# A change to a kernel

A Trainium2 kernel in raw Bass. Each change is traced through the code before it is run; then its result is given, and at the end why.

## The inputs

From the reference program:

~~~python
D_MODEL = 2048
BATCH = 1
SEQ = 512
DEPTH = 1
D_MIX = D_MODEL
W_POOL = D_MIX // 4
W_CONV = D_MIX // 4
W_DSA = D_MIX // 4
W_NSA = D_MIX - W_POOL - W_CONV - W_DSA
HEAD_DIM = 128
POOL_WINDOWS = (2, 4, 8, 16)
N_POOL_GROUPS = len(POOL_WINDOWS)
POOL_GROUP = W_POOL // N_POOL_GROUPS
CONV_WIDTH = 31
DSA_HEADS = W_DSA // HEAD_DIM
IDX_HEADS = 8
IDX_DIM = 64
DSA_TOPK_MAX = 256
NSA_HEADS = W_NSA // HEAD_DIM
NSA_CMP_BLOCK = 32
NSA_CMP_STRIDE = 16
NSA_SEL_BLOCK = 64
NSA_SEL_TOPK = 16
NSA_WINDOW = 512
Q_BLOCK = 128
D_FF = ((8 * D_MODEL + 3 * 256 - 1) // (3 * 256)) * 256
DN_ALPHA = (2 * DEPTH) ** 0.25
DN_BETA = (8 * DEPTH) ** -0.25
ATTN_SCALE = HEAD_DIM ** -0.5
IDX_SCALE = (IDX_HEADS * IDX_DIM) ** -0.5
IN_SIZES = (
    W_POOL,
    W_CONV, W_CONV,
    W_DSA, HEAD_DIM, HEAD_DIM,
    IDX_HEADS * IDX_DIM, IDX_DIM, IDX_HEADS,
    W_NSA,
    HEAD_DIM, HEAD_DIM,
    HEAD_DIM, HEAD_DIM,
    HEAD_DIM, HEAD_DIM,
    NSA_HEADS * 3,
)
def setup_inputs(seed: int = 0) -> dict:
    key = jax.random.key(seed)
    ks = jax.random.split(key, 24)
    L = DEPTH
    def nrm(k, shape, scale):
        return jax.random.normal(k, shape, jnp.float32) * scale
    return {
        'x': nrm(ks[0], (BATCH, SEQ, D_MODEL), 1.0),
        'w_in': nrm(ks[1], (L, D_MODEL, D_IN), D_MODEL ** -0.5),
        'w_out': nrm(ks[2], (L, D_MIX, D_MODEL), D_MIX ** -0.5 * DN_BETA),
        'pool_w': nrm(ks[3], (L, N_POOL_GROUPS, POOL_GROUP, POOL_GROUP), POOL_GROUP ** -0.5),
        'pool_scale': 1.0 + nrm(ks[4], (L, W_POOL), 0.1),
        'conv_w': nrm(ks[5], (L, CONV_WIDTH, W_CONV), CONV_WIDTH ** -0.5),
        'conv_b': nrm(ks[6], (L, W_CONV), 0.02),
        'conv_ln_g': 1.0 + nrm(ks[7], (L, W_CONV), 0.05),
        'conv_ln_b': nrm(ks[8], (L, W_CONV), 0.02),
        'conv_pw_w': nrm(ks[9], (L, W_CONV, W_CONV), W_CONV ** -0.5),
        'conv_pw_b': nrm(ks[10], (L, W_CONV), 0.02),
        'cmp_pos_k': nrm(ks[11], (L, NSA_CMP_BLOCK, HEAD_DIM), 0.1),
        'cmp_pos_v': nrm(ks[12], (L, NSA_CMP_BLOCK, HEAD_DIM), 0.1),
        'cmp_k_w1': nrm(ks[13], (L, NSA_CMP_BLOCK * HEAD_DIM, HEAD_DIM), (NSA_CMP_BLOCK * HEAD_DIM) ** -0.5),
        'cmp_k_w2': nrm(ks[14], (L, HEAD_DIM, HEAD_DIM), HEAD_DIM ** -0.5),
        'cmp_v_w1': nrm(ks[15], (L, NSA_CMP_BLOCK * HEAD_DIM, HEAD_DIM), (NSA_CMP_BLOCK * HEAD_DIM) ** -0.5),
        'cmp_v_w2': nrm(ks[16], (L, HEAD_DIM, HEAD_DIM), HEAD_DIM ** -0.5),
        'ln1_g': 1.0 + nrm(ks[17], (L, D_MODEL), 0.05),
        'ln1_b': nrm(ks[18], (L, D_MODEL), 0.02),
        'ln2_g': 1.0 + nrm(ks[19], (L, D_MODEL), 0.05),
        'ln2_b': nrm(ks[20], (L, D_MODEL), 0.02),
        'w_gate_up': nrm(ks[21], (L, D_MODEL, 2 * D_FF), D_MODEL ** -0.5),
        'w_down': nrm(ks[22], (L, D_FF, D_MODEL), D_FF ** -0.5 * DN_BETA),
    }
def setup_inputs(seed=0):
    import zlib
    import numpy as np
    out = dict(_drawn_inputs(seed))
    spreads = {}
    factors = {'conv_b': 8.0,
     'conv_ln_g': 6.256,
     'conv_ln_b': 24.303,
     'conv_pw_b': 8.0,
     'cmp_pos_k': 8.0,
     'cmp_pos_v': 7.445,
     'cmp_k_w1': 4.116,
     'cmp_k_w2': 4.119,
     'ln1_b': 2.731,
     'ln2_b': 2.875,
     'pool_scale': 3.813}
    for name, (base, spread) in spreads.items():
        noise = np.random.default_rng([zlib.crc32(name.encode()), seed]).standard_normal(out[name].shape)
        drawn = base * np.exp(spread * noise) if base else spread * noise
        out[name] = jnp.asarray(drawn.astype(out[name].dtype))
    for name, factor in factors.items():
        out[name] = (out[name] * factor).astype(out[name].dtype)
    return out
~~~

## The kernel

This version passes the check below. Parts that the changes do not touch are left out, as marked.

~~~python
from collections import namedtuple
from contextlib import ExitStack
import numpy as np
import concourse.bass as bass
from concourse import mybir
F32 = mybir.dt.float32
F32R = mybir.dt.float32r
ALU = mybir.AluOpType
ACT = mybir.ActivationFunctionType
AX = mybir.AxisListType
P = 128
SEQ = 512
# ... lines 13 to 15 left out
D_FF = 5632
# ... lines 17 to 21 left out
N_CMP = (SEQ - CMP_BLOCK) // CMP_STRIDE + 1
N_COL = N_CMP + 1
COL_TILES = P // N_COL
ALPHA = 2.0 ** 0.25
LN_EPS = 1e-5
ATTN_SCALE = float(P) ** -0.5
IDX_SCALE = float(IDX_HEADS * IDX_DIM) ** -0.5
SLOPES_DSA = [2.0 ** -(2 * h + 1) for h in range(HEADS)]
SLOPES_NSA = [2.0 ** -(2 * h + 2) for h in range(HEADS)]
MASKED = -1e30
PICKED = -3e38
SLAB = 2048
C_POOL, C_A, C_G, C_DQ, C_IQ, C_IK, C_NQ, C_NG = 0, 512, 1024, 1536, 2304, 2816, 2888, 4168
W_IKW, W_NG = IDX_DIM + IDX_HEADS, 3 * HEADS
W_PARTS = ((0, 0, 4), (1, 0, 4), (0, 4, 8), (1, 4, 8), (0, 8, KT), (1, 8, KT))
X_PARTS = ((0, 2), (2, 4), (4, 8), (8, 12), (12, KT))
FIRST_LOADS = (("w", 0), ("x", 0), ("w", 1), ("x", 1), ("w", 2), ("w", 3), ("x", 2), ("w", 4), ("w", 5), ("x", 3), ("x", 4))
N_IDX, N_IKWG, N_CONV, N_POOL, N_QKV = 0, 4, 5, 13, 17
N_IN = 33
N_OUT = 16
FF_CHUNKS = D_FF // P
FF_GROUPS = FF_CHUNKS // 4
S_IQ, S_IKWG, S_CONV, S_SPARE, S_POOL, S_DQ, S_DK, S_DV, S_NQ = 0, 4, 5, 9, 10, 14, 18, 19, 20
S_CK, S_CV, S_SK, S_SV, S_WK, S_WV = 24, 25, 26, 27, 28, 29
N_SLOTS = 30
CONV_OUT = [S_SPARE, S_CONV, S_CONV + 1, S_CONV + 2]
CONV_BANKS = [2, 3, 4, 5]
VEC_ROWS = CONV_WIDTH + 5
V_CB, V_LG, V_LB, V_PB, V_PS = range(CONV_WIDTH, VEC_ROWS)
UNITS = [(S_DQ + h, S_DK, S_DV, SLOPES_DSA[h]) for h in range(HEADS)]
for _h in range(HEADS):
    UNITS += [(S_NQ + _h, S_SK, S_SV, SLOPES_NSA[_h]), (S_NQ + _h, S_WK, S_WV, SLOPES_NSA[_h])]
N_UNITS = len(UNITS)
N_TILES = N_UNITS * TT
SLAB_OF = {S_POOL + g: N_POOL + g for g in range(4)}
SLAB_OF.update({S_DQ + s: N_QKV + s for s in range(16)})
T_SLOTS = [S_IQ, S_IQ + 1, S_IQ + 2, S_IQ + 3, S_IKWG, S_CONV + 3, S_CONV, S_CONV + 1]
RING = len(T_SLOTS)
EARLY = 6
TURN_LAG = EARLY
WEIGH_LAG = TURN_LAG + 2
OUT_LAG = WEIGH_LAG + 1
LO_LAG = OUT_LAG + 1
X1_BANKS = [0, 1, 2, 3, 4, 5, 0, 1, 2, 3, 6, 7, 0, 1, 2, 3]
PE_BLOCKS = 2
SEL_OFF = [None, 0, 2 * P, 5 * P]
# ... lines 68 to 74 stand in the diff
PIECES = 7
LOWS = 12
Unit = namedtuple("Unit", "u q par m k")
def ff_units():
    kinds = []
    for g in range(FF_GROUPS - 1):
        kinds += [(4 * g, None), (4 * g + 1, None), (4 * g + 2, None), (None, 2 * g), (None, 2 * g + 1), (4 * g + 3, None)]
    kinds += [(FF_CHUNKS - 4, None), (FF_CHUNKS - 3, None)]
    return [Unit(u, PIECES * u, u % 2, m, k) for u, (m, k) in enumerate(kinds)]
FF_UNITS = ff_units()
TAIL_Q = PIECES * len(FF_UNITS)
N_DOWN = 2 * (FF_GROUPS - 1)
def low_count(m, part):
    last = m // 4 == FF_GROUPS - 1
    first = {"a12": 5, "a22": 6, "s21": 7, "s4": 8}[part]
    return LOWS * (m // 4) + first + (m % 4) * (2 if last else 4)
def head_of(u):
    return u if u < HEADS else HEADS + (u - HEADS) // 2
def closes_head(u):
    return u < HEADS or (u - HEADS) % 2 == 1
def build(nc, x, x_t, w_in, w_out, pool_w, pool_scale, conv_w, conv_b, conv_ln_g, conv_ln_b, conv_pw_w,
          conv_pw_b, cmp_pos_k, cmp_pos_v, cmp_k_w1, cmp_k_w2, cmp_v_w1, cmp_v_w2, ln1_g, ln1_b,
          ln2_g, ln2_b, w_gate_up, w_down, out):
    with ExitStack() as ctx:
        def sb(name, shape, dt=F32, where=ctx):
            return where.enter_context(nc.sbuf_tensor(name, shape, dt))
        def sem(name):
            return ctx.enter_context(nc.semaphore(name))
        psum = ctx.enter_context(nc.psum_tensor("psum", [P, 8, SEQ], F32))
        eps = sb("eps", [P, 1])
        std = sb("std", [P, TT])
        w_room = sb("w_room", [P, 4 * SLAB + P + SHIFT], F32R)
        w_hi, w_lo = (w_room[:, SHIFT + at:SHIFT + at + 2 * SLAB].rearrange("p (s n) -> p s n", s=2)
                      for at in (0, 2 * SLAB + P))
# ... lines 109 to 114 stand in the diff
                return sb(name, shape, F32, mixing)
            proj = sbm("proj", [P, N_SLOTS, SEQ])
            dist = sbm("dist", [P, SEQ])
            sel = sbm("sel", [P, 9 * P])
            pt = sbm("pt", [P, 2, 13 * P])
            blk = sbm("blk", [P, 2, CMP_BLOCK * CMP_BLOCK])
            cmp_p = sbm("cmp_p", [P, 16 * N_COL])
            vecs = sbm("vecs", [P, 4, VEC_ROWS])
            pos = sbm("pos", [P, 2 * CMP_BLOCK])
            iwg = sbm("iwg", [P, TT, W_IKW + W_NG])
            cmp_dist = sbm("cmp_dist", [P, TT * N_COL])
            cmp_kT = sbm("cmp_kT", [P, N_COL])
            cmp_h = sbm("cmp_h", [P, 2, N_COL])
            cmp_v = sbm("cmp_v", [P, P])
            ident_sum = sbm("ident_sum", [P, N_COL])
            w2 = sbm("w2", [P, 2, P])
            inv_count = sbm("inv_count", [P, 16])
            top8 = sbm("top8", [P, 8])
            row_max = sbm("row_max", [P, RING])
            neg_max = sbm("neg_max", [P, RING])
            row_sum = sbm("row_sum", [P, RING])
            row_inv = sbm("row_inv", [P, RING])
            cmp_m = sbm("cmp_m", [P, 16])
            cmp_r = sbm("cmp_r", [P, 16])
            v1_room = sbm("v1_room", [P, SLAB])
            ident = sbm("ident", [P, P])
        feed = ExitStack()
        feed_ctx = ctx.enter_context(feed)
        acc_scope = ExitStack()
        with acc_scope:
            acc = sb("acc", [P, TT, D_MODEL], F32, acc_scope)
        nat = sb("nat", [P, 2, SEQ], F32, feed)
        hs4 = sb("hs4", [P, 2, 2, HALF_TOKS], F32R, feed)
# ... lines 148 to 154 stand in the diff
        h01 = sb("h01", [P, 2, 2, SEQ], F32R, feed)
        a11_scope = ExitStack()
        with a11_scope:
            a11 = sb("a11", [P, KT // 2, HALF_TOKS], F32, a11_scope)
        h23 = sb("h23", [P, 2, 2, SEQ], F32R, feed)
        a2_scope = ExitStack()
        with a2_scope:
            below_s1 = sb("below_s1", [P, SHIFT], F32, a2_scope)
            s1 = sb("s1", [P, KT // 2, HALF_TOKS], F32, a2_scope)
            below_a2 = sb("below_a2", [P, SLAB], F32, a2_scope)
            a21 = sb("a21", [P, KT // 2, HALF_TOKS], F32, a2_scope)
            a22 = sb("a22", [P, KT // 2, HALF_TOKS], F32, a2_scope)
        x_room = sb("x_room", [P, 4 * SLAB + SHIFT], F32R, feed)
        xs_1, xs_2 = (x_room[:, SHIFT + at:SHIFT + at + 2 * SLAB].rearrange("p (a k n) -> p a k n", a=2, n=HALF_TOKS)
                      for at in (0, 2 * SLAB))
        first_norm = ExitStack()
        with first_norm:
            ln1_gain = sb("ln1_gain", [P, D_MODEL], F32, first_norm)
            ln1_bias = sb("ln1_bias", [P, D_MODEL], F32, first_norm)
        s4_scope = ExitStack()
        with s4_scope:
            xs_4 = sb("xs_4", [P, 2, KT // 2, HALF_TOKS], F32R, s4_scope)
        ln2_gain = sb("ln2_gain", [P, D_MODEL], F32, feed)
        ln2_bias = sb("ln2_bias", [P, D_MODEL], F32, feed)
        tail_sums = sb("tail_sums", [P, TT - 1, 4], F32, feed)
        minus_mean = sb("minus_mean", [P, TT - 1], F32, feed)
        square_sum = sb("square_sum", [P, TT - 1], F32, feed)
        gains, biases = (ln1_gain, ln2_gain), (ln1_bias, ln2_bias)
        x_raw = proj[:, 0:KT, :]
        vec_nat = sel[0:VEC_ROWS, 0:SEQ]
        pos_nat = sel[0:2 * CMP_BLOCK, SEQ:SEQ + P]
        later = cmp_p[:, 0:P]
        ones = cmp_p[:, P:2 * P]
        ik_high = blk[64:128, 0, 0:SEQ]
        relu_ring = pt[:, :, :].rearrange("p a b -> p (a b)")[:, 0:6 * SEQ].rearrange("p (r s) -> p r s", r=6)
        squares = relu_ring
        rstd_conv = proj[:, S_CONV + 3, :]
        tmp_a, tmp_b = blk[:, 0, 0:SEQ], blk[:, 0, SEQ:2 * SEQ]
        cmp_pre = proj[:, S_IKWG, 0:2 * P]
        cmp_pT = blk[:, 0, 0:SEQ]
        spare_1, spare_2 = ((x_room[:, at:at + SLAB], x_room[:, at + SLAB:at + 2 * SLAB])
                            for at in (SHIFT, SHIFT + 2 * SLAB))
        spare_4 = tuple(xs_4[:, a, :, :].rearrange("p k n -> p (k n)") for a in range(2))
        late = [(x_room[:, at:at + GRAN], x_room[:, at + GRAN:at + 2 * GRAN]) for at in range(0, 8 * GRAN, 2 * GRAN)]
        raw_slot = [raw[:, i // 2, (i % 2) * GRAN:(i % 2 + 1) * GRAN] for i in range(4)] + \
            [raw_c[:, i, :] for i in range(2)]
        def ring_hi(at):
            r = at % 4
            return w_room[:, r * GRAN:r * GRAN + GRAN]
        def ring_lo(at):
            r = at % 4
            return w_room[:, P + (4 + r) * GRAN:P + (4 + r) * GRAN + GRAN]
        def block_pair(room):
            flat = room[:, :, :, :].rearrange("p a j n -> p (a j n)")
            return tuple(flat[:, at:at + GRAN].rearrange("p (a j n) -> p a j n", a=2, j=2) for at in (0, GRAN))
        h11, hs3 = block_pair(h01)
        h12, h22 = block_pair(h23)
        x11, x12, x21, x22 = (stage[:, at, :, :] for at in range(4))
        hs2, hs1 = hs21[:, :, :, 0:HALF_TOKS], hs21[:, :, :, HALF_TOKS:SEQ]
        def h_tile(k, part, i):
            room = ((h11, h12), (hs3, h22))[i // 2][k // 2]
            return room[:, part, k % 2, (i % 2) * P:(i % 2 + 1) * P]
        kh = KT // 2
        s_hi = {"s1": xs_1[:, 1, :, :], "s2": xs_2[:, 0, :, :], "s4": xs_4[:, 0, :, :],
                "s3": act_hi[:, 0:kh, HALF_TOKS:SEQ]}
# ... lines 220 to 232 stand in the diff
        pt_flat = pt[:, :, :].rearrange("p a b -> p (a b)")
        aux_weights = {"v0": proj[:, S_IQ:S_IQ + 4, :].rearrange("p k s -> p (k s)"), "v1": v1_room[:, :],
                       "pool": pt_flat[:, 0:SEQ], "pw": pt_flat[:, SEQ:SEQ + SLAB]}
        raw_loaded = [sem(f"raw_loaded{i}") for i in range(2)]
        aux_loaded = {name: sem(f"aux_loaded_{name}") for name in aux_weights}
        aux_used = sem("aux_used")
        split_begun = sem("split_begun")
        hi_done = sem("hi_done")
        split_done = sem("split_done")
        slab_done = sem("slab_done")
        x_loaded = [sem(f"x_loaded{i}") for i in range(len(X_PARTS))]
        small_loaded = sem("small_loaded")
        const_ready = sem("const_ready")
        ident_ready = sem("ident_ready")
        xt_hi = sem("xt_hi")
        xt_lo = sem("xt_lo")
        bank_free = [sem(f"bank_free{i}") for i in range(2)]
        vec_t = sem("vec_t")
        vec_ready = sem("vec_ready")
        iwg_t = sem("iwg_t")
        iwg_ready = sem("iwg_ready")
        gates_ready = sem("gates_ready")
        ik_dup = sem("ik_dup")
        logit_done = sem("logit_done")
        relu_done = sem("relu_done")
        relu_used = sem("relu_used")
        dve = sem("dve")
        conv_out = sem("conv_out")
        channel_sum = sem("channel_sum")
        mean_done = sem("mean_done")
        centred = sem("centred")
        squared = sem("squared")
        var_done = sem("var_done")
        std_ready = sem("std_ready")
        normed = sem("normed")
        silu_ready = sem("silu_ready")
        pw_done = sem("pw_done")
        pool_in = sem("pool_in")
        pool_done = sem("pool_done")
        v_t = sem("v_t")
        v_nat = sem("v_nat")
        blk_ready = sem("blk_ready")
        cmp_pre_ready = sem("cmp_pre_ready")
        cmp_pre_t = sem("cmp_pre_t")
        gelu_ready = sem("gelu_ready")
        cmp2_done = sem("cmp2_done")
# ... lines 279 to 342 left out
        c22_ready = sem("c22_ready")
        g2_ready = sem("g2_ready")
        h1_ready = sem("h1_ready")
        h2_ready = sem("h2_ready")
# ... lines 347 to 536 left out
        def _(pool):
# ... lines 538 to 541 left out
            def identity(made):
                nc.gpsimd.memset(feed_ident, 0.0).then_inc(const_ready, 1)
                pool.wait_ge(const_ready, made)
                nc.gpsimd.affine_select(out=feed_ident, in_=feed_ident, compare_op=ALU.not_equal, fill=1.0,
                                        base=0, pattern=[[-1, P]], channel_multiplier=1).then_inc(ident_ready, 1)
            def split(slot, loads, n, words=SLAB, dst=None, used=-1):
# ... lines 548 to 554 left out
                nc.gpsimd.tensor_scalar(hi, raw[:, slot, 0:words], 1.0, 1.0, ALU.mult, ALU.mult)\
# ... lines 556 to 589 left out
            def normalise(g):
# ... lines 591 to 594 left out
                if u < HEADS:
                    ins = nc.gpsimd.tensor_scalar(p, p, inv, 1.0, ALU.mult, ALU.mult)
                else:
                    col = W_IKW + 3 * ((u - HEADS) // 2) + 1 + (u - HEADS) % 2
                    ins = nc.gpsimd.tensor_scalar(p, p, inv, iwg[:, i, col:col + 1], ALU.mult, ALU.mult)
                ins.then_inc(prob_ready, 1)
            def split_piece(m, c):
# ... lines 602 to 606 left out
                nc.gpsimd.tensor_scalar(w_hi[:, slot, cols], raw[:, slot, cols], 1.0, 1.0,
                                        ALU.mult, ALU.mult).then_inc(piece_hi, 1)
# ... lines 609 to 663 left out
        def _(pe):
# ... lines 665 to 671 left out
            def feature_slab(bank, slot, ready, m=P):
                pe.wait_ge(split_done, ready)
                for k in range(KT):
                    cols = slice(k * m, (k + 1) * m)
                    mm = passes(psum[0:m, bank, :], w_hi[:, slot, cols], w_lo[:, slot, cols],
# ... lines 677 to 770 left out
            def mix_product(m):
                bank, chunk = MIX_BANKS[m], MIX_ORDER[m]
                if m >= 4:
                    pe.wait_ge(mix_split, m - 3)
                if chunk < 4:
                    pe.wait_ge(pool_in, chunk + 1)
                    nc.tensor.matmul(psum[:, bank, :], aux_weights["pool"][:, chunk * P:(chunk + 1) * P],
                                     proj[:, S_POOL + chunk, :], start=True, stop=True).then_inc(pool_done, 1)
                    return
                for c in range(4):
                    at = c * SEQ + (chunk - 4) * P
                    mm = nc.tensor.matmul(psum[:, bank, :], aux_weights["pw"][:, at:at + P], proj[:, CONV_OUT[c], :],
# ... lines 783 to 909 left out
            def turn_x1(i):
                pe.wait_ge(x1_ready[i], 1)
                pe.wait_ge(ident_ready, 2)
                for q in range(4):
# ... lines 914 to 920 left out
                    for k in range(4):
                        mm = nc.tensor.transpose(psum[:, X1_BANKS[e], k * P:(k + 1) * P],
                                                 acc[:, i, (4 * q + k) * P:(4 * q + k + 1) * P], feed_ident)
# ... lines 924 to 964 left out
            early, after = slice(0, HALF_TOKS), slice(HALF_TOKS, SEQ)
# ... lines 966 to 977 left out
            def chunk(un):
# ... lines 979 to 991 left out
                product(un, 2, r2, s_hi["s2"], s_lo_part["s2"], False)
# ... lines 993 to 999 left out
                product(un, 4, r2, s_hi["s3"], s_lo_part["s3"], False)
                product(un, 5, r1[par], act_hi[:, kh:KT, early], act_lo[:, kh:KT, early], False)
                pe.wait_ge(p167_copied, m + 1)
                product(un, 6, r2, act_hi[:, kh:KT, after], act_lo[:, kh:KT, after], False)
# ... lines 1004 to 1013 left out
                                         skip_group_check=not opens)
                        mm = nc.tensor.matmul(out_ap[:, i, :], room[:, 0, j, toks], w_l[:, cols], start=False,
                                              stop=j == 1, skip_group_check=not opens)
                mm.then_inc(gran_done, 1)
            def down(un):
                k, g = un.k, un.k // 2
                if k % 2 == 0:
                    pe.wait_ge(hid_lo, LOWS * (g + 1))
                if k > 0:
                    pe.wait_ge(x11_copied, k)
                down_product(un, 0, d1, h11, True)
                if k % 2 == 0:
                    pe.wait_ge(c12_done, 4 * g + 4)
                    pe.wait_ge(c11_done, 4 * g + 2)
                else:
                    pe.wait_ge(x12_added, k)
                down_product(un, 1, d3, hs1, True)
                pe.wait_ge(down_seeded, k + 1)
                down_product(un, 2, d2, hs2, False)
                pe.wait_ge(x22_copied, k + 1)
                down_product(un, 3, d3, hs4, False)
                pe.wait_ge(x12_copied, k + 1)
                down_product(un, 4, d2, hs3, False)
                down_product(un, 5, d1, h12, False)
                pe.wait_ge(x22_added, k + 1)
                down_product(un, 6, d2, h22, False)
            def down_products(i, k, stat, w_h, w_l, col):
                cols, out_ap = slice(col * SEQ, (col + 1) * SEQ), psum[:, stat, :]
                nc.tensor.matmul(out_ap, h_tile(k, 0, i), w_h[:, cols], start=k == 0, stop=False)
                nc.tensor.matmul(out_ap, h_tile(k, 1, i), w_h[:, cols], start=False, stop=False)
                return nc.tensor.matmul(out_ap, h_tile(k, 0, i), w_l[:, cols], start=False, stop=k == 3)
            for un in FF_UNITS:
                if un.k is None:
                    chunk(un)
                else:
                    down(un)
            added = TILES0 + 16
            hid_last = LOWS * (FF_GROUPS - 1) + 8
            for e in range(16):
                i, n = e // 4, e % 4
                if e < 2:
                    pe.wait_ge(x21_copied, N_DOWN)
                elif e < 4:
                    pe.wait_ge(x11_copied, N_DOWN)
                elif e >= 8:
                    pe.wait_ge(tile_added, added + e - 8 + 1)
                elif e == 4:
# ... lines 1061 to 1066 stand in the diff
                        pe.wait_ge(hid_lo, hid_last - 2)
                    if k == 3 and n == 0 and i in (0, 2):
                        pe.wait_ge(hid_lo, hid_last - 1 + i // 2)
                    if i == 0 and piece < 4:
                        pe.wait_ge(lo_ready, TAIL_Q + piece + 1)
                    elif i == 0:
                        pe.wait_ge(late_low, piece - 3)
                    w_h, w_l = late[piece - 4] if piece >= 4 else (ring_hi(TAIL_Q + piece), ring_lo(TAIL_Q + piece))
                    mm = down_products(i, k, e % 8, w_h, w_l, k % 2)
                mm.then_inc(tail_tile, 1)
            pe.wait_ge(ones_ready, 1)
            pe.wait_ge(ln_loaded, 64)
            pe.wait_ge(tile_added, added + 4 * (TT - 2) + PE_BLOCKS + 1)
            for n in range(PE_BLOCKS):
                nc.tensor.matmul(psum[:, n, :], ones_row, ln2_bias[0:1, n * SEQ:(n + 1) * SEQ], start=True, stop=False)
            pe.wait_ge(ident_ready, 3)
            for _ in range(24):
                nc.tensor.transpose(psum[:, PE_BLOCKS, 0:P], feed_ident, feed_ident)
            pe.wait_ge(diagonal_ready, 1)
            for n in range(PE_BLOCKS):
                pe.wait_ge(tail_centred, n + 1)
                nc.tensor.matmul(psum[:, n, :], rstd_diagonal, acc[:, TT - 1, n * SEQ:(n + 1) * SEQ], start=False, stop=True)\
                    .then_inc(affine_done, 1)
        @block.scalar
        def _(act):
            def part_high(n, k0, k1):
                at = slice(k0 * P, k1 * P)
                nc.scalar.copy(w_hi[:, n % 2, at], raw[:, n % 2, at]).then_inc(part_hi, 1)
            for kind, j in FIRST_LOADS:
                if kind == "w":
                    act.wait_ge(part_loaded[j], 16)
                    part_high(*W_PARTS[j])
                else:
                    act.wait_ge(x_loaded[j], 16)
                    for k in range(*X_PARTS[j]):
                        nc.scalar.copy(act_hi[:, k, :], x_raw[:, k, :]).then_inc(xt_hi, 1)
            act.wait_ge(raw_loaded[0], 16)
            act.wait_ge(slab_done, 1)
            part_high(2, 0, kh)
            part_high(2, kh, KT)
            def copy_out(n, slot, scale=1.0, rows=P):
                act.wait_ge(slab_done, n + 1)
                nc.scalar.activation(proj[0:rows, slot, :], psum[0:rows, n % 2, :], ACT.Copy,
                                     scale=scale).then_inc(bank_free[n % 2], 1)
            def conv_gate(c):
                n = N_CONV + 2 * c
                act.wait_ge(slab_done, n + 1)
# ... lines 1114 to 1153 left out
            for c in range(4):
                act.wait_ge(normed, c + 1)
                nc.scalar.activation(proj[:, CONV_OUT[c], :], proj[:, CONV_OUT[c], :], ACT.Silu,
# ... lines 1157 to 1251 left out
            def gate(j):
# ... lines 1253 to 1255 left out
                nc.scalar.activation(silu_g, psum[:, 4 + 2 * j, :], ACT.Silu).then_inc(silu_done, 1)
# ... lines 1257 to 1297 left out
            def chunk(un):
# ... lines 1299 to 1302 left out
                if m == 0:
                    act.wait_ge(silu_done, 2)
                else:
                    act.wait_ge(g2_ready, m)
                nc.scalar.copy(r2, r1[par]).then_inc(p1_seeded, 1)
                unit_high(un, 4)
                if kind in (1, 2):
                    act.wait_ge(h2_ready, m)
                    part_high(h22, prev, p167_temp)
                elif m > 0:
                    act.wait_ge(h2_ready, m)
                    part_high(h11, prev, nat[:, prev, 0:HALF_TOKS])
                act.wait_ge(gran_done, un.q + 2)
                if m > 0:
                    act.wait_ge(h1_ready, m)
                nc.scalar.copy(p5_temp, r3).then_inc(p5_copied, 1)
                unit_high(un, 5)
                if kind in (1, 2) and not last:
                    act.wait_ge(base_stored[1], 16)
                    act.wait_ge(s_nat, 6 * g + 2 * kind + 1)
                    part_high(hs21, prev, nat[:, prev, :])
                    act.wait_ge(s_nat, 6 * g + 2 * kind + 2)
                    part_high(hs4, prev, s_temp)
                elif kind == 3 and g == FF_GROUPS - 2 or kind == 0 and last:
                    part_high(hs3, prev, nat[:, prev, HALF_TOKS:SEQ])
                elif kind in (0, 3) and m > 0:
                    act.wait_ge(s_nat, 6 * (g + (1 if kind == 3 else 0)) + prev + 1)
                    part_high(hs3, prev, s_temp)
                act.wait_ge(gran_done, un.q + 3)
                if m == 0:
                    act.wait_ge(hid_ready, 2)
                elif kind in (1, 2):
                    act.wait_ge(hid_lo, low_count(m - 1, "a12"))
                nc.scalar.copy(p16_temp, r2).then_inc(p16_copied, 1)
                unit_high(un, 6)
                act.wait_ge(gran_done, un.q + 4)
                following(un, 0)
                act.wait_ge(gran_done, un.q + 5)
                if kind in (1, 2):
                    act.wait_ge(hid_lo, low_count(m - 1, "a22"))
                nc.scalar.copy(p167_temp, r2).then_inc(p167_copied, 1)
                following(un, 1)
                act.wait_ge(gran_done, un.q + 6)
                act.wait_ge(c22_ready, m + 1)
                nc.scalar.activation(p5_temp, r1[par], ACT.Silu).then_inc(c11_done, 1)
                following(un, 2)
                act.wait_ge(gran_done, un.q + 7)
                if m > 0:
                    act.wait_ge(h2_ready, m)
                nc.scalar.activation(g2_temp, r2, ACT.Silu).then_inc(g2_ready, 1)
                if kind in (0, 1):
                    act.wait_ge(h1_ready, m + 1)
                    part_high(h12, j, p16_temp)
                following(un, 3)
            def down(un):
                k = un.k
                act.wait_ge(gran_done, un.q + 1)
                if k > 0:
                    act.wait_ge(x21_copied, k)
                nc.scalar.copy(d2, d1).then_inc(down_seeded, 1)
                unit_high(un, 4)
                act.wait_ge(gran_done, un.q + 2)
                if k == 0:
                    act.wait_ge(base_stored[3], 16)
                else:
                    act.wait_ge(x22_summed, 32 * k)
                nc.scalar.copy(x22, d3).then_inc(x22_copied, 1)
                unit_high(un, 5)
                act.wait_ge(gran_done, un.q + 3)
                if k == 0:
                    act.wait_ge(base_stored[2], 16)
                else:
                    act.wait_ge(x12_summed, 32 * k)
                nc.scalar.copy(x12, d2).then_inc(x12_copied, 1)
                unit_high(un, 6)
                act.wait_ge(gran_done, un.q + 4)
                following(un, 0)
                act.wait_ge(gran_done, un.q + 5)
                following(un, 1)
                act.wait_ge(gran_done, un.q + 6)
                if k > 0:
                    act.wait_ge(x11_summed, 32 * k)
                nc.scalar.copy(x11, d1).then_inc(x11_copied, 1)
                following(un, 2)
                act.wait_ge(gran_done, un.q + 7)
                if k > 0:
                    act.wait_ge(x21_summed, 32 * k)
                nc.scalar.copy(x21, d2).then_inc(x21_copied, 1)
                following(un, 3)
            act.wait_ge(slab_done, FF0)
            s_high_parts(0)
            s_high_parts(1)
            gate(0)
            c2 = FF_UNITS[0]
            unit_high(c2, 0)
            act.wait_ge(hid_ready, 1)
            s_high_parts(2)
            gate(1)
            act.wait_ge(s_low, 6)
            part_high(h11, 0, nat[:, 0, 0:HALF_TOKS])
            act.wait_ge(s_nat, 1)
            part_high(hs3, 0, s_temp)
            unit_high(c2, 1)
            act.wait_ge(slab_done, FF0 + 4)
            unit_high(c2, 2)
            unit_high(c2, 3)
            act.wait_ge(hid_ready, 2)
            part_high(h11, 1, nat[:, 1, 0:HALF_TOKS])
            act.wait_ge(s_nat, 2)
            part_high(hs3, 1, s_temp)
# ... lines 1413 to 1418 left out
            act.wait_ge(h2_ready, FF_CHUNKS - 2)
            part_high(h22, 1, p167_temp)
# ... lines 1421 to 1443 left out
        def _(ve):
# ... lines 1445 to 1474 left out
            def conv_value(c):
# ... lines 1476 to 1478 left out
                nc.vector.tensor_tensor(proj[:, S_CONV + c, :], psum[:, n % 2, :], proj[:, S_CONV + c, :],
                                        ALU.mult).then_inc(bank_free[n % 2], 1)
# ... lines 1481 to 1485 left out
            nc.vector.tensor_scalar(iwg[:, :, IDX_DIM:W_IKW], iwg[:, :, IDX_DIM:W_IKW], IDX_SCALE, None, ALU.mult)\
                .then_inc(iwg_ready, 1)
            ve.wait_ge(iwg_ready, 2)
            for i in range(1, TT):
# ... lines 1490 to 1492 left out
                for h in range(IDX_HEADS):
# ... lines 1494 to 1496 left out
                    if h > 0:
                        ve.wait_ge(relu_used, e)
                        nc.vector.scalar_tensor_tensor(out=score, in0=relu_ring[:, e % 6, 0:w], scalar=weight,
                                                       in1=score, op0=ALU.mult, op1=ALU.add).then_inc(relu_used, 1)
                    else:
                        nc.vector.tensor_scalar(score, relu_ring[:, e % 6, 0:w], weight, None, ALU.mult)\
# ... lines 1503 to 1510 left out
                link(nc.vector.tensor_scalar(score, score, 0.5 * PICKED, MASKED, ALU.is_gt, ALU.mult))
                link(nc.vector.tensor_tensor(score, score, dist[:, SEQ - w:SEQ], ALU.add))
            for c in range(4):
# ... lines 1514 to 1517 left out
                link(nc.vector.tensor_scalar(y[:, 1:], h_in[:, 0:SEQ - 1], vecs[:, c, tap:tap + 1],
                                             vecs[:, c, V_CB:V_CB + 1], ALU.mult, ALU.add))
                for tap in range(CONV_WIDTH - 2):
                    s = CONV_WIDTH - 1 - tap
                    link(nc.vector.scalar_tensor_tensor(out=y[:, s:], in0=h_in[:, 0:SEQ - s],
                                                        scalar=vecs[:, c, tap:tap + 1], in1=y[:, s:],
                                                        op0=ALU.mult, op1=ALU.add))
# ... lines 1525 to 1527 left out
                nc.vector.scalar_tensor_tensor(out=proj[:, CONV_OUT[c], :], in0=h_in, scalar=vecs[:, c, tap:tap + 1],
                                               in1=y, op0=ALU.mult, op1=ALU.add).then_inc(conv_out, 1)
            for g in range(4):
# ... lines 1531 to 1542 left out
                link(nc.vector.tensor_tensor(head, src[:, 0:win - 1], inv_count[:, 0:win - 1], ALU.mult))
                link(nc.vector.tensor_tensor(u[:, 0:win - 1], head, u[:, 0:win - 1], ALU.subtract))
                nc.vector.scalar_tensor_tensor(out=u[:, win - 1:], in0=src[:, win - 1:], scalar=1.0 / win,
                                               in1=u[:, win - 1:], op0=ALU.mult, op1=ALU.subtract)\
# ... lines 1547 to 1580 left out
            for c in range(4):
                y = proj[:, CONV_OUT[c], :]
                nc.vector.tensor_tensor(y, y, rstd_conv, ALU.mult).then_inc(normed, 1)
            def mix_lo(m, bank, **affine):
                lo, hi = act_lo[:, MIX_ORDER[m], :], act_hi[:, MIX_ORDER[m], :].bitcast(F32)
                ve.wait_ge(mix_hi, m + 1)
                if affine:
                    ins = nc.vector.scalar_tensor_tensor(out=lo, in0=psum[:, bank, :], in1=hi, op1=ALU.subtract,
                                                         **affine)
                else:
                    ins = nc.vector.tensor_tensor(lo, psum[:, bank, :], hi, ALU.subtract)
                ins.then_inc(mix_split, 1)
            def branch_lo(m):
                chunk = MIX_ORDER[m]
                if chunk < 4:
                    mix_lo(m, MIX_BANKS[m], scalar=vecs[:, chunk, V_PS:V_PS + 1], op0=ALU.mult)
                else:
                    mix_lo(m, MIX_BANKS[m], scalar=vecs[:, chunk - 4, V_PB:V_PB + 1], op0=ALU.add)
            def add_distance(g):
# ... lines 1600 to 1612 left out
                nc.vector.tensor_scalar(neg_max[:, g % RING:g % RING + 1], row_max[:, g % RING:g % RING + 1], 0.1 * MASKED,
                                        -UNITS[u][3], ALU.max, ALU.mult).then_inc(max_ready, 1)
# ... lines 1615 to 1650 left out
            def compressed_probs():
# ... lines 1652 to 1657 left out
                link(nc.vector.tensor_tensor(r, r, gates, ALU.mult))
                nc.vector.tensor_tensor(rows, rows, cmp_r[:, :].unsqueeze(2).to_broadcast([P, 16, N_COL]),
                                        ALU.mult).then_inc(cmp_prob, 1)
# ... lines 1661 to 1675 left out
            def add_out(n, i):
                cols = acc[:, i, n * SEQ:(n + 1) * SEQ]
                tile_ready(ve, n, N_IN + 4 * n + 3, i)
                nc.vector.scalar_tensor_tensor(out=cols, in0=cols, scalar=ALPHA, in1=psum[:, 4 * (n % 2) + i, :],
                                               op0=ALU.mult, op1=ALU.add).then_inc(tile_added, 1)
                ve.wait_ge(tile_added, TILES0 + 4 * n + i + 1)
                link(nc.vector.bn_stats(stats[:, i, n, :], cols))
            def add_tail(i, n, bank, tiles, count, with_stats):
# ... lines 1684 to 1686 left out
                nc.vector.tensor_tensor(cols, cols, psum[:, bank, :], ALU.add).then_inc(tile_added, 1)
# ... lines 1688 to 1693 left out
            def rstd_of(i, half):
                ve.wait_ge(std_done, TT * half + i + 1)
                link(nc.vector.reciprocal(rstd[:, i:i + 1], std[:, i:i + 1]))
                nc.vector.scalar_tensor_tensor(out=shift[:, i:i + 1], in0=moments[:, i, 0:1], scalar=-1.0,
                                               in1=rstd[:, i:i + 1], op0=ALU.mult, op1=ALU.mult)\
                    .then_inc(rstd_ready, 1)
            def centre(i, cols, count, half):
                ve.wait_ge(var_ready, count)
                y = acc[:, i, cols]
                link(nc.vector.scalar_tensor_tensor(out=y, in0=y, scalar=moments[:, i, 0:1],
                                                    in1=gains[half][:, cols], op0=ALU.subtract, op1=ALU.mult))
            def scale_and_shift(i, cols, count, done, half):
                ve.wait_ge(rstd_ready, count)
                y = acc[:, i, cols]
                nc.vector.scalar_tensor_tensor(out=y, in0=y, scalar=rstd[:, i:i + 1], in1=biases[half][:, cols],
                                               op0=ALU.mult, op1=ALU.add).then_inc(done[i], 1)
# ... lines 1710 to 1775 left out
            def third_sum(j):
                nc.vector.tensor_tensor(s_temp, nat[:, j, 0:HALF_TOKS], nat[:, j, HALF_TOKS:SEQ], ALU.subtract)\
# ... lines 1778 to 1783 left out
            def chunk(un):
                m, g = un.m, un.m // 4
                j, prev, kind = m % 2, (m - 1) % 2, m % 4
                last = g == FF_GROUPS - 1
                sums = kind in (1, 2) and not last
                firsts = kind in (0, 3) and m > 0
                ready_group = g + (1 if kind == 3 else 0)
                first_count = LOWS * ready_group + 2 * prev + 1
                final = ready_group == FF_GROUPS - 1
                nat_e, nat_a = nat[:, prev, 0:HALF_TOKS], nat[:, prev, HALF_TOKS:SEQ]
                unit_low(un, 4)
                if sums:
                    ve.wait_ge(h2_ready, m)
                    link(nc.vector.tensor_tensor(nat_a, nat_a, p167_temp, ALU.add))
                    nc.vector.tensor_tensor(nat_e, nat_a, nat_e, ALU.subtract).then_inc(s_nat, 1)
                    nc.vector.tensor_tensor(s_temp, s_temp, nat_a, ALU.subtract).then_inc(s_nat, 1)
                elif firsts and not final:
                    ve.wait_ge(h2_ready, m)
                    third_sum(prev)
                unit_low(un, 5)
                if kind in (1, 2):
                    part_low(h22, prev, p167_temp, low_count(m - 1, "a22"))
                elif firsts:
                    part_low(h11, prev, nat_e, first_count)
                unit_low(un, 6)
                if sums:
                    part_low(hs21, prev, nat[:, prev, :], low_count(m - 1, "s21"))
                elif firsts:
                    part_low(hs3, prev, nat_a if final else s_temp, first_count + 1)
                ve.wait_ge(gran_done, un.q + 4)
                ve.wait_ge(p16_copied, m + 1)
                nc.vector.tensor_tensor(p16_temp, r3, p16_temp, ALU.add).then_inc(c12_done, 1)
                following(un, 0)
                if sums:
                    part_low(hs4, prev, s_temp, low_count(m - 1, "s4"))
                ve.wait_ge(p5_copied, m + 1)
                ve.wait_ge(p167_copied, m + 1)
                nc.vector.tensor_tensor(p167_temp, p167_temp, p5_temp, ALU.add).then_inc(c22_ready, 1)
                following(un, 1)
                ve.wait_ge(c11_done, m + 1)
                ve.wait_ge(c12_done, m + 2)
                h1 = p16_temp if kind < 2 else nat[:, j, 0:HALF_TOKS]
                nc.vector.tensor_tensor(h1, p16_temp, p5_temp, ALU.mult).then_inc(h1_ready, 1)
                following(un, 2)
                if kind < 2:
                    ve.wait_ge(h1_ready, m + 1)
                    if not last:
                        link(nc.vector.tensor_tensor(s_temp, p16_temp, nat[:, j, 0:HALF_TOKS], ALU.add))
                    part_low(h12, j, p16_temp, low_count(m, "a12"))
                following(un, 3)
                ve.wait_ge(g2_ready, m + 1)
                ve.wait_ge(c22_ready, m + 1)
                h2 = p167_temp if kind < 2 else nat[:, j, HALF_TOKS:SEQ]
                nc.vector.tensor_tensor(h2, p167_temp, g2_temp, ALU.mult).then_inc(h2_ready, 1)
            def down(un):
                k = un.k
                unit_low(un, 4)
                unit_low(un, 5)
                unit_low(un, 6)
                following(un, 0)
                ve.wait_ge(gran_done, un.q + 5)
                ve.wait_ge(x22_copied, k + 1)
                nc.vector.tensor_tensor(x22, x22, d2, ALU.add).then_inc(x22_added, 1)
                ve.wait_ge(x12_copied, k + 1)
                nc.vector.tensor_tensor(x12, x12, d3, ALU.add).then_inc(x12_added, 1)
                following(un, 1)
                following(un, 2)
                following(un, 3)
            ve.wait_ge(x1_kept, 4 * TT)
            ve.wait_ge(slab_done, FF0)
            combine(0, s1, a21, a22, ALU.add)
            combine(1, a22, s1, a11, ALU.subtract)
            combine(2, a11, a11, a21, ALU.subtract)
            combine(3, a12, a12, a22, ALU.subtract)
            s_low_parts(0)
            s_low_parts(1)
            ve.wait_ge(slab_done, FF0 + 2)
            ve.wait_ge(silu_done, 1)
            ve.wait_ge(base_stored[0], 16)
            nc.vector.tensor_tensor(nat[:, 0, :], psum[:, 5, :], silu_g, ALU.mult).then_inc(hid_ready, 1)
            ve.wait_ge(hid_ready, 1)
            third_sum(0)
            s_low_parts(2)
            part_low(h11, 0, nat[:, 0, 0:HALF_TOKS], 1)
            part_low(hs3, 0, s_temp, 2)
            c2 = FF_UNITS[0]
            unit_low(c2, 0)
            unit_low(c2, 1)
            ve.wait_ge(slab_done, FF0 + 4)
            ve.wait_ge(silu_done, 2)
            nc.vector.tensor_tensor(nat[:, 1, :], psum[:, 7, :], silu_g, ALU.mult).then_inc(hid_ready, 1)
            ve.wait_ge(hid_ready, 2)
            third_sum(1)
            nc.vector.sem_inc(c12_done, 1)
            unit_low(c2, 2)
            unit_low(c2, 3)
            s_low_parts(3)
            part_low(h11, 1, nat[:, 1, 0:HALF_TOKS], 3)
            part_low(hs3, 1, s_temp, 4)
            for un in FF_UNITS:
                if un.k is None:
                    chunk(un)
                else:
                    down(un)
            late_piece(0)
            part_low(h22, 1, p167_temp, LOWS * (FF_GROUPS - 1) + 8)
            late_piece(1)
            added = TILES0 + 16
            def affine(i):
# ... lines 1893 to 1895 left out
                link(nc.vector.scalar_tensor_tensor(out=y, in0=y, scalar=minus_mean[:, i:i + 1], in1=ln2_gain[:, :],
                                                    op0=ALU.add, op1=ALU.mult))
                nc.vector.scalar_tensor_tensor(out=y, in0=y, scalar=rstd[:, i:i + 1], in1=ln2_bias[:, :],
                                               op0=ALU.mult, op1=ALU.add).then_inc(y_ready[i], 1)
            for e in range(16):
                i, n = e // 4, e % 4
                add_tail(i, n, e % 8, e + 1, added + e + 1, with_stats=i == TT - 1)
                if e == 0:
                    late_piece(2)
                    late_piece(3)
                    nc.vector.memset(ones_row, 1.0).then_inc(ones_ready, 1)
# ... lines 1907 to 1911 left out
            for n in range(4):
                y = acc[:, TT - 1, n * SEQ:(n + 1) * SEQ]
                nc.vector.scalar_tensor_tensor(out=y, in0=y, scalar=moments[:, TT - 1, 0:1],
                                               in1=ln2_gain[:, n * SEQ:(n + 1) * SEQ],
                                               op0=ALU.subtract, op1=ALU.mult).then_inc(tail_centred, 1)
                if n == 0:
# ... lines 1918 to 1920 left out
                    nc.vector.tensor_scalar(rstd_diagonal, feed_ident, rstd[:, TT - 1:TT], None, ALU.mult)\
                        .then_inc(diagonal_ready, 1)
                if n >= PE_BLOCKS:
                    ve.wait_ge(tail_centred, n + 1)
                    nc.vector.scalar_tensor_tensor(out=y, in0=y, scalar=rstd[:, TT - 1:TT],
                                                   in1=ln2_bias[:, n * SEQ:(n + 1) * SEQ],
                                                   op0=ALU.mult, op1=ALU.add).then_inc(y_ready[TT - 1], 1)
# ... lines 1928 to 1945 left out
~~~

## The check

Each version is built for the chip and then run in the instruction-level simulator with its race detector on. The run must end, and the outputs must be finite and agree with the reference within bounds. A version can fail by a data race, a semaphore race, a deadlock, NaN or inf, wrong values, a read of memory that it has not written, or a refusal by the build. The simulator fills memory that was never written with NaN and refuses most reads of bytes that still belong to an earlier tile.

## Change 1, to the kernel above

~~~diff
--- before.py
+++ after.py
@@ -68,7 +68,7 @@
 MIX_ORDER = [0, 1, 4, 5, 6, 7, 2, 3] + list(range(8, 16))
 MIX_BANKS = [4, 5, 6, 7, 4, 5, 6, 7]
 GRAN = SLAB // 2
-SHIFT = 8
+SHIFT = 16
 HALF_TOKS = SEQ // 2
 S_ORDER = ("s1", "s2", "s4", "s3")
 TAIL_SLOTS = ((0, 32), (2, 32), (4, 63), (5, 63), (1, 32), (3, 32), (0, 33), (2, 33))
@@ -109,6 +109,7 @@
         act = sb("act", [P, 2, KT, SEQ], F32R)
         act_hi, act_lo = act[:, 0, :, :], act[:, 1, :, :]
         raw = sb("raw", [P, 2, SLAB])
+        between = sb("between", [P, P - SHIFT])
         mixing = ExitStack()
         with mixing:
             def sbm(name, shape):
@@ -148,7 +149,7 @@
         hs21 = sb("hs21", [P, 2, 2, SEQ], F32R, feed)
         stage = sb("stage", [P, 4, 2, SEQ], F32, feed)
         raw_c = sb("raw_c", [P, 2, GRAN], F32, feed)
-        temps = sb("temps", [P, 5, HALF_TOKS], F32, feed)
+        temps = sb("temps", [P, 4, HALF_TOKS], F32, feed)
         a12_scope = ExitStack()
         with a12_scope:
             a12 = sb("a12", [P, KT // 2, HALF_TOKS], F32, a12_scope)
@@ -220,13 +221,14 @@
         s_lo_part = {"s1": xs_1[:, 0, :, :], "s2": xs_2[:, 1, :, :], "s4": xs_4[:, 1, :, :],
                      "s3": act_lo[:, 0:kh, HALF_TOKS:SEQ]}
         s_source = {"s1": s1, "s2": a22, "s4": a12, "s3": a11}
-        g2_temp, s_temp, p5_temp, p16_temp, p167_temp = (temps[:, i, :] for i in range(5))
-        rstd_diagonal, ones_row = temps[:, 0, 0:P], temps[0:1, 0, P:2 * P]
-        feed_ident, small = temps[:, 1, 0:P], temps[:, 1, P:2 * P]
+        s_temp, p5_temp, p16_temp, p167_temp = (temps[:, i, :] for i in range(4))
+        g2_temp = psum[:, 6, HALF_TOKS:SEQ]
+        rstd_diagonal, ones_row = temps[:, 1, 0:P], temps[0:1, 1, P:2 * P]
+        feed_ident, small = temps[:, 0, 0:P], temps[:, 0, P:2 * P]
         stats = small[:, 0:TT * 24].rearrange("p (i n s) -> p i n s", i=TT, n=4)
         moments = small[:, TT * 24:TT * 26].rearrange("p (i s) -> p i s", i=TT)
         rstd, shift = small[:, TT * 26:TT * 27], small[:, TT * 27:TT * 28]
-        silu_g = temps[:, 3:5, :].rearrange("p a n -> p (a n)")
+        silu_g = temps[:, 2:4, :].rearrange("p a n -> p (a n)")
         r1 = [psum[:, 4 + i, 0:HALF_TOKS] for i in range(2)]
         r2, r3 = psum[:, 6, 0:HALF_TOKS], psum[:, 7, 0:HALF_TOKS]
         d1, d2, d3 = psum[:, 2:4, :], psum[:, 0:2, :], psum[:, 5:8:2, :]
@@ -1061,6 +1063,7 @@
                     pe.wait_ge(c11_done, FF_CHUNKS - 2)
                     pe.wait_ge(g2_ready, FF_CHUNKS - 2)
                     pe.wait_ge(c12_done, FF_CHUNKS - 1)
+                    pe.wait_ge(h2_ready, FF_CHUNKS - 2)
                 for k in range(4):
                     piece = 2 * n + k // 2
                     if e == 0 and k == 0:
~~~

### Trace

1. The diff, hunk by hunk.
 - `SHIFT` goes from 8 to 16. It touches `w_room`, `w_hi`, `w_lo`, `below_s1`, `x_room`, `xs_1`, `xs_2`, `spare_1` and `spare_2`.
 - New tile `between`, `P - SHIFT` = 112 words, stands after `raw` and before the `mixing` scope.
 - `temps` shrinks from 5 to 4 rows of 256 words.
 - `s_temp, p5_temp, p16_temp, p167_temp` become rows 0 to 3, and `g2_temp` becomes `psum[:, 6, HALF_TOKS:SEQ]`. `rstd_diagonal` and `ones_row` move to row 1, `feed_ident` and `small` to row 0, and `silu_g` to rows 2:4.
 - The tail on PE gains `pe.wait_ge(h2_ready, FF_CHUNKS - 2)`.

2. Geometry of `SHIFT`. `w_room` has 4*2048+128+16 = 8336 words. `w_hi` is 16..4112, and `w_lo` is 4240..8336, ending on the last word. `ring_lo(3)` ends at 128+8192 = 8320, inside. `x_room` has 8208 words; the tiles it overlays are `below_s1` 16, `s1` 2048, `below_a2` 2048, `a21` 2048 and `a22` 2048, which also sum to 8208. So `xs_1[:, 0]` still lies exactly on `s1`, and `xs_2[:, 0]` and `xs_2[:, 1]` on `a21` and `a22`. The `late` pieces end at 8192. In bounds.

3. Does the new size of `temps` move the overlays? Taking scopes as a stack, `acc` (8192 words) overlays `nat`, `hs4`, `hs21` and `stage`, whose sum is 1024+1024+2048+4096 = 8192, unchanged. `raw_c` ends at 10240, `temps` at 11264 (formerly 11520), `h01` at 13312 and `h23` at 15360. `x_room` now starts at 15360, which is exactly the end of `proj` (30*512), so it still takes no word of `proj`.
 `x_room` ends at 23568, against 23816 before. The region from there (`ln1_gain`, `xs_4`, `ln2_gain`) now also covers the last 16 words of `cmp_dist`, plus `cmp_kT`, `cmp_h` and `cmp_v`. Formerly that region began inside `ident_sum` and already covered `w2`, the `row_max` to `row_inv` rings and `v1_room`. The softmax rings live through the attention units, so its loads had to come late already. The loads' waits are left out, so nothing firm follows about `cmp_v`.

4. Space. Base before: 8328+16384+4096 = 28808 words, plus a feed top of 23816+4096 = 27912, giving 56720. Now: 8336+16384+4096+112 = 28928, plus 23568+4096 = 27664, giving 56592. The small tiles are unchanged. This peak falls by 128 words. The mixing top is lower than the feed top. No space refusal arises.

5. The renamed rows. `silu_g` was rows 3:5, that is `p16_temp` and `p167_temp`; rows 2:4 are the same two names. `feed_ident` and `small` still share `s_temp`'s row. `rstd_diagonal` and `ones_row` formerly shared `g2_temp`'s row and now share `p5_temp`'s.
 Can the `memset(ones_row, 1.0)` at e == 0 strike a live `p5_temp`? Its last writer is ACT's `activation(p5_temp, r1[par], ACT.Silu)`, and DVE passed `ve.wait_ge(c11_done, m + 1)` for the last chunk. Its last reader is DVE's `tensor_tensor(h1, p16_temp, p5_temp, ALU.mult)`; with kind 1 DVE then waits `h1_ready` m+1. That closes it.

6. Operand legality of the new `g2_temp`. ACT writes fp32 into PSUM, which is allowed. DVE's `tensor_tensor(h2, p167_temp, g2_temp, ALU.mult)` has one PSUM input and one SBUF input; the Trainium skill's PSUM page allows at most one. Legal. The ACT instruction reads and writes bank 6 itself, which is one engine.

7. Byte hazards on the upper half of bank 6. `gate(1)` leaves Silu's source in bank 6, read by ACT before ACT ever writes `g2_temp`. In chunk m, ACT waits `h2_ready, m` before overwriting `g2_temp`, so DVE's read for chunk m-1 is done. DVE reads after `g2_ready, m + 1`. By bytes the buffer is ordered. The seeded accumulation uses columns 0:256 only, and ACT writes do not change the written-bits.

8. Bank hazards. Formerly DVE's h2 multiply read only SBUF. Now it reads bank 6 on all four quadrants. The Trainium skill's PSUM page says two engines must not touch one bank and quadrant at once, even in disjoint columns. Which other engine uses bank 6 near this read?
 - ACT in the next chunk: `act.wait_ge(g2_ready, m)`, then `nc.scalar.copy(r2, r1[par])`, writing bank 6 columns 0:256.
 - PE in the next chunk: `product(un, 2, r2, ...)`, writing the same bank.
 Does either wait for `h2_ready`?

9. Middle trip, chunk m-1 = 4 followed by chunk m = 5 (kind 1). ACT finishes Silu, so `g2_ready` = 5. It then runs `part_high(h12, ...)` (kind 0), `following(un, 3)`, and enters chunk 5. The printed waits before the seed are `g2_ready, 5`, already met by ACT itself; lines 1299 to 1302 are left out, and the seed's source `r1[par]` requires the unit's first product. The first `h2_ready, 5` wait in ACT's printed code stands after the seed: `unit_high(un, 4)`, then `if kind in (1, 2): act.wait_ge(h2_ready, m)`. That wait would be superfluous if the earlier lines already held it.
 DVE in chunk 4 reaches its bank 6 read only after `part_low(h12, ...)` and `following(un, 3)`.

10. Could the first product of chunk 5 itself imply that the read is over? DVE's four `following` calls prepare the next unit's pieces 0 to 3, since `unit_low(un, 4)` opens the next chunk; the prologue likewise calls `unit_low(c2, 0)` to `unit_low(c2, 3)`. So pieces 0 to 3 are low-split before h2, and only piece 4 comes after it. Product 0 of chunk 5 can therefore finish, and the seed can start, before h2. Product 2 needs the seed and piece 2, also earlier than h2. Its own lines up to `product(un, 2, ...)` are partly left out.

11. Timing of the same trip. Product 0 has 8 blocks with N = 256 in three passes, roughly 2.7 µs if each matmul takes about 107 ns. ACT's Silu, `part_high` and a 1024-word high copy take a little over 2 µs. DVE's low piece takes more than 1 µs, and if it follows that high copy, h2 lands near 3 µs. The seed becomes ready at about the same time. The estimate does not separate them, and no printed semaphore does.

12. The added tail wait. All chunks m = 0..41 give `h2_ready` = 42 = `FF_CHUNKS - 2`, so it can be met; DVE's last h2 precedes its tail and needs nothing from e >= 4. It guards bank 6 before PE's e = 6. It covers only the end, not the forty-one chunk boundaries of step 9.

13. Weighing. Overlays, space, row renames, operand legality and byte order hold as far as printed. The fault met first is bank 6: DVE's h2 read of `g2_temp` against ACT's seed copy into `r2`, and behind it PE's product 2, with no printed order. The earliest boundary is chunk 0 to chunk 1. The remaining doubt is the omitted waits at the chunk heads. The forecast is a PSUM bank conflict.

Verdict before the run: it fails with a data race (chance of passing: 27 in 100).

### Result

The version failed with a data race.

~~~text
PsumBankConflict: PSUM bank conflict (core 0): DVE READ(psum) and the earlier PE WRITE(psum) both use PSUM bank 6, partitions 0-31, and nothing orders them: the earlier instruction is PE instruction #3329 and engine DVE is only synchronized with PE instructions through #3276.
Prior Instruction I-4435 :  PE Matmult out=[dt.float32@psum_set+3072:[[4096, 128], [1, 256]]] in=[dt.float32r@x_room_set+6416:[[8208, 128], [1, 256]], dt.float32r@w_room_set+1152:[[8336, 128], [1, 128]]] start_tensor_calc=False stop_tensor_calc=False tile_size=(128, 128) tile_position=(0, 0) 
Current Instruction I-18302 : DVE TensorTensor wait:S[c22_ready]>=1 out=[dt.float32@temps_set+768:[[1024, 128], [1, 256]]] in=[dt.float32@temps_set+768:[[1024, 128], [1, 256]], dt.float32@psum_set+3328:[[4096, 128], [1, 256]]] op=AluOpType.mult  update:S[h2_ready]++1
~~~

## Trying a fix

Steps 8 to 10 found it. PE #3329 writes `psum_set+3072`, bank 6, with weights at `w_room_set+1152`: product 2 of chunk 1. DVE's read at `+3328` is chunk 0's h2. Ordering `h2_ready` before the seed also covers ACT's write.

~~~diff
--- before.py
+++ after.py
@@ -1308,4 +1308,5 @@
                 else:
                     act.wait_ge(g2_ready, m)
+                    act.wait_ge(h2_ready, m)
                 nc.scalar.copy(r2, r1[par]).then_inc(p1_seeded, 1)
                 unit_high(un, 4)
~~~

ACT seeds bank 6 only after the previous chunk's h2 read. PE's product 2 accumulates on that seed, so its left-out wait on `p1_seeded` likely carries the order on. DVE's h2 for chunk m-1 precedes `unit_low(un, 4)` of chunk m and needs nothing from ACT's seed, so no cycle arises. Down units leave bank 6 alone, and the tail has its wait. The remaining risk is a later fault among the moved overlays, which the first one hid. Chance of passing: 87 in 100.

The patched version passed the check.

The patched version passed in the simulator and was not run on a chip. The run confirms that the added wait orders DVE's h2 read before the next seed and before PE's later writes to bank 6. PE's own wait on `p1_seeded` is left out, as the forecast says. The patch cures the fault and keeps the whole change. It gives up the overlap of h2 with the next chunk's seed and product 2. No run tested the tail wait or the new overlays alone.

## Why change 1 failed

Two engines may not use one PSUM bank and quadrant at once, even in disjoint columns; the rule is the one of step 8, from the PSUM page. Before the change `g2_temp` lay in SBUF, so h2 touched no bank. The only later waits it then needed were those that guard its bytes, such as ACT's before it overwrites `g2_temp`.

On a chip an overlap raises `PSUM_COLLISION` and the read can return wrong data (PSUM page); whether these two overlap is timing, not run.

The trace in hindsight. The forecast was right. Steps 8 to 10 decided it: a bank 6 read, with the next chunk's product 2 needing only pieces split before h2. Step 13 put ACT's seed copy first; the message names PE's product 2 and does not mention the seed.

Step 10: "only piece 4 comes after it" is false, since `unit_low(un, 5)` and `unit_low(un, 6)` also come after h2, in the next chunk; pieces 0 to 3 still come before it. Step 12 counts 41 chunk boundaries, but not all are like the one of step 9: ten of them have two down units between, where PE's wait on `x22_added` already puts h2 before the next chunk, leaving 31 where a chunk follows directly.

Steps 9 and 10 rested partly on left-out waits at the chunk heads; the message settles those for chunk 1. Step 3's doubt about `cmp_v` is settled for the simulator, because the patched version keeps that layout.

To carry over. When a temporary moves from SBUF into the unused columns of a PSUM bank, check the other engines' uses of that bank in the same quadrants, before and after, in any columns, and find what orders each against the temporary's writer and reader.
